# A change to a kernel

A Trainium2 kernel in Tile. Each change is traced through the code before it is run; then its result is given, and at the end why.

## The inputs

From the reference program:

~~~python
D_MODEL = 1024
BATCH = 1
SEQ = 1024
DEPTH = 2
CHUNK = 64
Q_BLOCK = 128
MIX_WIDTH = D_MODEL
SSM_WIDTH = MIX_WIDTH // 2
SSM_GROUP_CH = 16
SSM_GROUPS = SSM_WIDTH // SSM_GROUP_CH
SSM_STATE = 64
ATTN_WIDTH = MIX_WIDTH - SSM_WIDTH
DIFF_HEADS = 4
DIFF_V_DIM = ATTN_WIDTH // DIFF_HEADS
DIFF_QK_DIM = DIFF_V_DIM // 2
QK_WIDTH = DIFF_HEADS * 2 * DIFF_QK_DIM
ROT_DIM = DIFF_QK_DIM // 4
ROT_HALF = ROT_DIM // 2
ROPE_THETA = 500000.0
IN_WIDTH = SSM_WIDTH + 2 * QK_WIDTH + ATTN_WIDTH
FFN_DIM = 2816
CONV_WIDTH = 3
EPS = 1e-6
kernel_name = "hybrid_s5_diffattn_convffn_trunk"
~~~

The reference program's inputs, by name, type and shape:

~~~text
x: float32 [1, 1024, 1024]
positions: int32 [1, 1024]
norm_mix: float32 [2, 1024]
w_in: float32 [2, 1024, 2048]
ssm_lambda_re: float32 [2, 32, 64]
ssm_lambda_im: float32 [2, 32, 64]
ssm_log_step: float32 [2, 32]
ssm_b_re: float32 [2, 32, 64, 16]
ssm_b_im: float32 [2, 32, 64, 16]
ssm_c_re: float32 [2, 32, 16, 64]
ssm_c_im: float32 [2, 32, 16, 64]
ssm_d: float32 [2, 32, 16]
ssm_w_glu: float32 [2, 512, 1024]
ssm_norm: float32 [2, 512]
lambda_q1: float32 [2, 64]
lambda_k1: float32 [2, 64]
lambda_q2: float32 [2, 64]
lambda_k2: float32 [2, 64]
attn_subln: float32 [2, 128]
w_out: float32 [2, 1024, 1024]
norm_ffn: float32 [2, 1024]
w_up: float32 [2, 1024, 5632]
w_conv: float32 [2, 3, 5632]
b_conv: float32 [2, 5632]
w_down: float32 [2, 2816, 1024]
norm_final: float32 [1024]
~~~

## The kernel

This version passes the check below. Parts that the changes do not touch are left out, as marked.

~~~python
import math
from contextlib import ExitStack
import concourse.bass as bass
import concourse.tile as tile
from concourse import mybir
from concourse.masks import make_identity
from concourse._compat import with_exitstack
F32 = mybir.dt.float32
F32R = mybir.dt.float32r
BF16 = mybir.dt.bfloat16
I32 = mybir.dt.int32
AF = mybir.ActivationFunctionType
ALU = mybir.AluOpType
AX = mybir.AxisListType
MAGIC = 12582912.0
TWO_PI = 2.0 * math.pi
PARTS = [6.0, 0.25, 0.03125, 0.001953125]
PARTS.append(TWO_PI - sum(PARTS))
LN2_HI = 0.693359375
LN2_LO = math.log(2.0) - LN2_HI
RSQRT_SEED = float(0x5F3759DF + 0x40000000 - 0x00400000)
DEPTH = 2
D = 1024
T = 1024
SSM = 512
NG = 32
NH = 4
FFN = 2816
NF = FFN // 128
EPS = 1e-6
ROT_HALF = 8
ROPE_THETA = 500000.0
DENSE = [("hv", 0), ("h", 1), ("u", 0), ("u", 1), ("h", 2), ("v", 1), ("h", 3)]
INV_FREQ = [1.0, 0.1939227432012558, 0.03760603070259094, 0.007292664609849453, 0.0014142135623842478, 0.00027424818836152554, 5.3182957344688475e-05, 1.0313385246263351e-05]
LG = 19
SY = 8
MASK = -(2.0 ** 100)
NW = 9
PAIRS = [2, 2, 2, 3]
NPAIR = sum(PAIRS)
TAIL = list(range(2 * NPAIR, NF))
UP_ORDER = ["11", "12", "s2", "s1", "s3", "22", "s4"]
DN_ORDER = ["11", "12", "s2", "s3", "s1", "22", "s4"]
PARTNER = {"11": "11", "12": "21", "s4": "22", "22": "t4", "s1": "t1", "s2": "t2", "s3": "t3"}
@with_exitstack
def trunk_kernel(ctx: ExitStack, tc: tile.TileContext, A: dict, out: bass.AP, dbg: dict):
    nc = tc.nc
    V, G, PE, dma = nc.vector, nc.gpsimd, nc.tensor, nc.sync.dma_start
    x_in = A["x"][0]
    P4 = ctx.enter_context(tc.tile_pool(name="p4", bufs=49))
    PC = ctx.enter_context(tc.tile_pool(name="pc", bufs=1))
    PW = ctx.enter_context(tc.tile_pool(name="pw", bufs=1))
    MM = ctx.enter_context(tc.tile_pool(name="mm", bufs=2, space=bass.MemoryType.PSUM))
    SM = ctx.enter_context(tc.tile_pool(name="sm", bufs=2, space=bass.MemoryType.PSUM))
    BG = ctx.enter_context(tc.tile_pool(name="bg", bufs=2, space=bass.MemoryType.PSUM))
    DR = ctx.enter_context(tc.tile_pool(name="dr", bufs=1, space=bass.MemoryType.DRAM))
    def s4(name):
        return P4.tile([128, 1024], F32, tag="s4", name=name)
    def w4(name):
        return s4(name)
    def mmt(name):
        return MM.tile([128, 1024], F32, tag="mm", name=name)
    def smt(name):
        return SM.tile([128, 512], F32, tag="sm", name=name)
    def bgt(name):
        return BG.tile([128, 512], F32, tag="bg", name=name)
    def tiny(name, n=32):
        assert n <= 32
        return PW.tile([128, 32], F32, tag="tiny", bufs=13, name=name)[:, :n]
    def few(name, n):
        assert n <= 8
        return PW.tile([128, 8], F32, tag="few", bufs=8, name=name)[:, :n]
    def pair(name, n):
        assert n <= 2
        return PW.tile([128, 2], F32, tag="pair", bufs=14, name=name)[:, :n]
    def wk(name, n):
        assert n <= 256
        return PW.tile([128, 256], F32, tag="wk", bufs=2, name=name)[:, :n]
    def act(o, i, f, **kw):
        return nc.scalar.activation(o, i, f, **kw)
    def tt(o, a, b, op):
        V.tensor_tensor(o, a, b, op=op)
    def ts(o, a, s1, s2, op0, op1):
        V.tensor_scalar(o, a, s1, s2, op0, op1)
    def stt(o, a, s, b, op0, op1):
        return V.scalar_tensor_tensor(o, a, s, b, op0, op1)
    MUL, ADD, SUB = ALU.mult, ALU.add, ALU.subtract
    def show(name, src):
        if name in dbg:
            dma(dbg[name], src)
    class Tasks:
        def __init__(self):
            self.q, self.late = [], []
        def store(self, dst, src):
            self.late.append((dst, src))
        def flush(self):
            late, self.late = self.late, []
            for dst, src in late:
                dma(dst, src)
        def add(self, gen):
            e = [gen, 0]
            self.q.append(e)
            return e
        def step(self, e):
            if e[1] > 0:
                e[1] -= 1
                return
            n = next(e[0], self)
            if n is self:
                self.q.remove(e)
            else:
                e[1] = n or 0
        def tick(self):
            self.flush()
            for e in list(self.q):
                self.step(e)
        def finish(self, *es):
            es = es or self.q
            while any(e in self.q for e in es):
                self.tick()
    bg = Tasks()
    store = bg.store
    ident = PC.tile([128, 128], F32, name="ident")
    make_identity(nc, ident)
    cst = PC.tile([128, 4], F32, name="cst")
# ... lines 126 to 131 left out
    msk = PC.tile([128, 192], BF16, name="msk")
# ... lines 133 to 149 left out
        V.tensor_single_scalar(t.bitcast(I32), t.bitcast(I32), 23, op=ALU.logical_shift_left)
        stt(o, q, 1.0, t, ADD, MUL)
    def red2pi(r, th, n, times):
        src = th
        for _ in range(times):
            k = tiny("rd_k", n)
            ts(k, src, 1.0 / TWO_PI, MAGIC, MUL, ADD)
            ts(k, k, -MAGIC, None, ADD, ALU.bypass)
            for p in PARTS:
                stt(r, k, -p, src, MUL, ADD)
                src = r
        ts(r, r, math.pi, -math.pi, ALU.min, ALU.max)
    def sincos(s, c, r, n):
        a = tiny("sc_a", n)
        act(s, r, AF.Sin)
        act(a, r, AF.Abs)
        act(c, a, AF.Sin, scale=-1.0, bias=halfpi)
    def newton(y, ss, n, inv, eps):
        mh = few("nw_m", n)
        a = few("nw_a", n)
        ts(mh, ss, -0.5 * inv, -0.5 * eps, MUL, ADD)
        V.tensor_single_scalar(a.bitcast(I32), mh.bitcast(I32), 1, op=ALU.logical_shift_right)
        ts(y.bitcast(I32), a.bitcast(I32), -1.0, RSQRT_SEED, MUL, ADD)
        for it in range(3):
            if n == 1:
                stt(a, y, mh, y, MUL, MUL)
            else:
                tt(a, y, y, MUL)
                tt(a, a, mh, MUL)
            if it < 2:
                stt(y, a, 1.5, y, ADD, MUL)
            else:
                stt(a, a, 0.5, y, ADD, MUL)
                tt(y, y, a, ADD)
    def split(dst, src, eng):
        hi, lo = dst[:, 0:512], dst[:, 512:1024]
        act(hi.bitcast(F32R), src, AF.Copy)
        eng.tensor_tensor(lo.bitcast(F32R), src, hi, op=SUB)
        return hi.bitcast(F32R), lo.bitcast(F32R)
    class Ring:
        def __init__(self, alloc, depth, stages):
            self.alloc, self.depth, self.extra = alloc, depth, stages
            self.loads, self.nload, self.jobs, self.made, self.pos = [], 0, [], [], 0
            self.fences = []
            self.early, self.nearly = 2, 0
        def load(self, fn):
            self.loads.append([fn, None])
            return len(self.loads) - 1
        def job(self, need, fn, pre=None):
            self.jobs.append((need, fn, pre))
        def src(self, h):
            return self.loads[h][1]
        def upto(self, n):
            while self.nload < min(n, len(self.loads)):
                e = self.loads[self.nload]
                e[1] = e[0]()
                self.nload += 1
        def pump(self, n):
            stop = min([len(self.jobs)] + self.fences[:1])
            while len(self.made) < min(n, stop):
# ... lines 210 to 218 left out
                self.upto(need + 1 + self.extra)
        def take(self, n=1):
            self.pump(self.pos + max(n, self.depth))
            r = self.made[self.pos:self.pos + n]
            self.pos += n
            return r
    class Seven:
        def __init__(self, ring, kind, srcs, need, eng):
            self.ring, self.kind, self.srcs, self.need, self.eng = ring, kind, srcs, need, eng
            self.tmp, self.v = None, {}
        def block(self, name):
            h, c = self.srcs[name]
            return self.ring.src(h)[:, c:c + 512]
        def job(self, need, name):
            def pre():
                self.v[name] = self.value(name)
            self.ring.job(need, lambda d: split(d, self.v.pop(name), self.eng(name)), pre)
        def value(self, name):
# ... lines 237 to 256 left out
            elif name == "t3":
                v = b("12")
                e.tensor_tensor(v, b("22"), v, op=SUB)
            elif name == "s4":
                v = b("12")
                e.tensor_tensor(v, v, self.tmp[:, 512:1024], op=SUB)
            else:
                v = b("21")
                e.tensor_tensor(v, self.tmp[:, 512:1024], v, op=SUB)
            return v
        def spill(self, dst):
            todo, summed, rounded = list(DN_ORDER), None, None
            while todo or summed or rounded:
                if rounded:
                    (n, v, d), rounded = rounded, None
                    self.eng(n).tensor_tensor(d[:, 512:1024].bitcast(F32R), v, d[:, 0:512], op=SUB)
                    store(dst[n], d)
                if summed:
                    (n, v), summed = summed, None
                    d = s4("ao")
                    act(d[:, 0:512].bitcast(F32R), v, AF.Copy)
                    rounded = n, v, d
                if todo:
                    n = todo.pop(0)
                    summed = n, self.value(n)
                yield
    class Held:
        def __init__(self, *tiles):
            self.tiles = tiles
        def src(self, h):
            return self.tiles[h]
    W = Ring(w4, NW, 2)
    A7 = Ring(lambda n: s4("a" + n), 8, 2)
    def wcols(w, k0, kn, c0, n):
        return w[k0 * 128:(k0 + kn) * 128, c0:c0 + n].rearrange("(k p) n -> p k n", p=128)
# ... lines 292 to 295 left out
            def load(k=k):
                st = s4("st")
                v = st.rearrange("p (k n) -> p k n", k=m)
                for src, c0 in parts:
                    dma(v[:, :, c0:c0 + src.shape[2]], src[:, k:k + m, :])
                return st
# ... lines 302 to 305 left out
    def take_plain(kn, n):
        per = 512 // n
        r = []
        for hi, lo in W.take(kn // per):
            for q in range(per):
                r.append((hi[:, q * n:q * n + n], lo[:, q * n:q * n + n]))
        return r
    def tile_load(src, name):
        def load():
            st = s4(name)
            dma(st if len(src.shape) == 2 else st.rearrange("p (k n) -> p k n", k=src.shape[1]), src)
            return st
        return load
    for l in range(DEPTH):
        w = A["w_in"][l]
        for kind, i in [(c, i) for kind, i in DENSE for c in kind]:
            if kind == "u":
                plain([(wcols(w, 0, 8, 256 * i, 256), 0)])
            elif kind == "v":
                plain([(wcols(w, 0, 8, 1536 + 256 * i, 256), 0)])
            else:
                plain([(wcols(w, 0, 8, 512 + 128 * i, 128), 0), (wcols(w, 0, 8, 1024 + 128 * i, 128), 128)])
        w = A["ssm_w_glu"][l]
# ... lines 329 to 333 left out
        sv = []
        for f in range(NF):
            h = [W.load(tile_load(wcols(A["w_up"][l], 0, 8, 128 * f + FFN * n, 128), "wu")) for n in range(2)]
            src = {"11": (h[0], 0), "12": (h[0], 512), "21": (h[1], 0), "22": (h[1], 512)}
            sv.append(Seven(W, "s", src, h[1], lambda name: G))
        order = [(f, n) for f in (0, 1) for n in UP_ORDER[:2]] + [(f, n) for f in (0, 1) for n in UP_ORDER[2:]]
        order += [(f, n) for f in range(2, NF) for n in UP_ORDER]
        W.fences.append(len(W.jobs) + len(UP_ORDER) + 2)
        for f, n in order:
            sv[f].job(sv[f].srcs["11" if n in ("11", "12") else "22"][0], n)
        W.fences.append(len(W.jobs))
        p0 = 0
        for np_ in PAIRS:
            sv = []
            for p in range(p0, p0 + np_):
                h = [W.load(tile_load(A["w_down"][l][128 * (2 * p + o):128 * (2 * p + o) + 128, :], "wd"))
                     for o in range(2)]
                src = {"11": (h[0], 0), "12": (h[0], 512), "21": (h[1], 0), "22": (h[1], 512)}
                sv.append(Seven(W, "t", src, h[1], lambda name: G))
            for n in DN_ORDER:
                for q in range(np_):
                    sv[q].job(sv[q].srcs["11" if n == "11" else "22"][0], PARTNER[n])
            p0 += np_
        for f in TAIL:
            h = W.load(tile_load(A["w_down"][l][128 * f:128 * f + 128, :], "wd"))
            for q in range(2):
                W.job(h, lambda d, h=h, q=q: split(d, W.src(h)[:, 512 * q:512 * q + 512], G))
    def mm3(o, l, r, first, last, go_on=False):
        PE.matmul(o, l[0], r[0], start=first, stop=False, skip_group_check=go_on)
        PE.matmul(o, l[0], r[1], start=False, stop=False, skip_group_check=go_on)
        PE.matmul(o, l[1], r[0], start=False, stop=last, skip_group_check=go_on)
    class Pieces:
        def __init__(self, name, kt, tn):
            self.name, self.kt, self.tn, self.t = name, kt, tn, {}
            assert kt * tn == 1024
        def tile(self, k, c):
            key = (k // self.kt, c // self.tn)
            if key not in self.t:
                self.t[key] = tuple(s4(f"{self.name}{q}") for q in "hl")
            return self.t[key]
        def put(self, k, kn, c, n, src, view=lambda v: v, eng=V):
            hi, lo = (view(t.rearrange("p (k n) -> p k n", k=self.kt)
                           [:, k % self.kt:k % self.kt + kn, c % self.tn:c % self.tn + n])
                      for t in self.tile(k, c))
            act(hi.bitcast(F32R), src, AF.Copy)
            eng.tensor_tensor(lo.bitcast(F32R), src, hi, op=SUB)
        def get(self, k, c, n):
            return tuple(t.bitcast(F32R).rearrange("p (k n) -> p k n", k=self.kt)
                         [:, k % self.kt, c % self.tn:c % self.tn + n] for t in self.tile(k, c))
        def tok(self, k, t):
            return self.get(k, 128 * t, 128)
    def gbc(src, name):
        g = s4(name)
        dma(g, src.partition_broadcast(128))
        return g
    squares, scaled, copies = [], [], []
    def norm_rows(xs, g, os):
        n = len(xs)
        ss, y = few("ss", n), few("rstd", n)
        for i, (x, o) in enumerate(zip(xs, os)):
            squares.append(act(o, x, AF.Square, accum_out=ss[:, i:i + 1]))
        newton(y, ss, n, 1.0 / D, EPS)
        for i, (x, o) in enumerate(zip(xs, os)):
            scaled.append(stt(o, x, y[:, i:i + 1], g, MUL, MUL))
    def turned(hs, k):
        n = 128 * len(hs)
        ps = bgt("nt")
        for q in range(2):
            for i, hn in enumerate(hs):
                PE.transpose(ps[:, q * n + 128 * i:q * n + 128 * i + 128],
                             hn[:, (k + q) * 128:(k + q + 1) * 128], ident)
        return ps[:, :2 * n].rearrange("p (k n) -> p k n", k=2)
    def norm_to(xs, g, H, ts_):
        hs = [s4("hn") for _ in xs]
        norm_rows(xs, g, hs)
        yield 1
        for k in range(0, 8, 2):
            H.put(k, 2, 128 * ts_[0], 128 * len(hs), turned(hs, k))
            if k % 4 == 2:
                yield
    cosr = PC.tile([128, 8, 8], F32, name="cosr")
    sinr = PC.tile([128, 8, 8], F32, name="sinr")
    def rope_tables():
        pos_i = tiny("pos_i", 8).bitcast(I32)
        dma(pos_i, A["positions"][0].rearrange("(t p) -> p t", p=128))
        pos_f = tiny("pos_f", 8)
        V.tensor_copy(pos_f, pos_i)
        frq = tiny("frq", 8)
        for i in range(ROT_HALF):
            G.memset(frq[:, i:i + 1], INV_FREQ[i])
        for h in range(2):
            th, r = tiny("th"), tiny("r")
            tt(th.rearrange("p (t f) -> p t f", f=8), frq.unsqueeze(1).to_broadcast([128, 4, 8]),
               pos_f[:, 4 * h:4 * h + 4].unsqueeze(2).to_broadcast([128, 4, 8]), MUL)
            red2pi(r, th, 32, 2)
            sincos(sinr[:, 4 * h:4 * h + 4, :].rearrange("p t f -> p (t f)"),
                   cosr[:, 4 * h:4 * h + 4, :].rearrange("p t f -> p (t f)"), r, 32)
    ud = [DR.tile([8, 128, 128], F32, name=f"ud{i}") for i in range(2 * 4)]
    yd = [DR.tile([128, 1024], F32, name=f"yd{i}") for i in range(2 * 4)]
    xm = [DR.tile([128, 1024], F32, name=f"xm{i}") for i in range(8)]
    gd = [[DR.tile([128, 1024], F32, name=f"gd{l}_{f}") for f in range(NF)] for l in range(2)]
    xd = [DR.tile([128, 1024], F32, name=f"xd{i}") for i in range(8)]
    ad = [[{n: DR.tile([128, 1024], F32, name=f"ad{l}_{p}_{n}") for n in DN_ORDER} for p in range(NPAIR)]
          for l in range(2)]
    pk = [[DR.tile([128, 512], F32, name=f"pk{l}_{b}") for b in range(16)] for l in range(2)]
    rt = [[[DR.tile([128, 1024], F32, name=f"rt{l}_{q}_{i}") for i in range(2)] for q in range(4)] for l in range(2)]
    pw1 = [[DR.tile([128, 384], F32, name=f"pw{l}_{b}") for b in range(16)] for l in range(2)]
    od = [[DR.tile([128, 1024], F32, name=f"od{l}_{h}") for h in range(NH)] for l in range(2)]
    kd = [[DR.tile([16, 8, 256], F32, name=f"kd{l}_{o}") for o in range(4)] for l in range(2)]
    def clear_kd():
        zero = s4("zero")
        G.memset(zero[0:16], 0.0)
        for l in range(2):
            for o in range(4):
                dma(kd[l][o][:, :, 0:128], zero[0:16].rearrange("p (g n) -> p g n", g=8))
    def s5_prelude(l, P):
        rw, pt, dt_ = s4("rw"), s4("pt"), s4("D8")
        def row(src, c):
            r = rw[0:32, c:c + 128]
            dma(r[:, 0:64], src)
            dma(r[:, 64:128], src)
            return r
        iota, ii = dt_[:, 512:640], dt_[:, 640:768].bitcast(I32)
        G.iota(ii, pattern=[[1, 128]], base=0, channel_multiplier=0)
        V.tensor_copy(iota, ii)
        rows_ = row(A["ssm_lambda_re"][l], 0), row(A["ssm_lambda_im"][l], 128)
        st = tiny("st")
        dma(st, A["ssm_log_step"][l].partition_broadcast(128))
        Xt, cnt = s4("X"), s4("cn")
        X = Xt.rearrange("p (s g c) -> p s g c", s=2, c=16)
        for s, nm in ((0, "ssm_b_re"), (1, "ssm_b_im")):
            src = A[nm][l].rearrange("g p c -> p g c")
            dma(X[0:64, s], src)
            dma(X[64:128, 1 - s], src)
        cn = cnt[:, 0:768].rearrange("p (o q n) -> p o q n", o=4, q=3)
        for q, nm in ((0, "ssm_c_re"), (1, "ssm_c_im"), (2, "ssm_c_re")):
            dma(cn[:, :, q, :], A[nm][l].rearrange("(o g) c p -> (g c) o p", o=4))
        D8 = dt_[0:16, 0:512]
        dma(D8, A["ssm_d"][l].rearrange("g c -> (g c)").partition_broadcast(16))
        yield 2
        ps = bgt("lrp")
        for i in range(2):
            PE.transpose(ps[:, 32 * i:32 * i + 32], rows_[i], ident[0:32, 0:32])
        lr, li = tiny("lrt"), tiny("lit")
        act(lr, ps[:, 0:32], AF.Copy)
        act(li, ps[:, 32:64], AF.Copy)
        step, mag = tiny("step"), tiny("mag")
        pexp(step, st, 32)
# ... lines 482 to 488 left out
        XC = XCt.rearrange("p (s g c) -> p s g c", s=2, c=16)
        for h in range(2):
            ps = bgt("ct")
            for o in range(2):
                PE.transpose(ps[:, 128 * o:128 * o + 128], cnt[:, 192 * (2 * h + o):192 * (2 * h + o) + 128], ident)
                PE.transpose(ps[:, 256 + 128 * o:384 + 128 * o],
                             cnt[:, 192 * (2 * h + o) + 64:192 * (2 * h + o) + 192], ident)
            act(XCt[:, 256 * h:256 * h + 256], ps[:, 0:256], AF.Copy)
            act(XCt[:, 512 + 256 * h:768 + 256 * h], ps[:, 256:512], AF.Copy, scale=nsgn)
        th, r = tiny("th"), tiny("r")
        tt(th, step, li, MUL)
# ... lines 500 to 503 left out
        f8 = tiny("f8")
        ts(f8, r, 8.0 / TWO_PI, None, MUL, ALU.bypass)
        k = tiny("f8k")
        ts(k, f8, MAGIC, -MAGIC, ADD, ADD)
        tt(f8, f8, k, SUB)
        fh, fl = pt[:, 704:736], pt[:, 736:768]
        c17 = 1.5 * 2.0 ** (23 - 17)
        ts(fh, f8, c17, -c17, ADD, ADD)
        tt(fl, f8, fh, SUB)
        P["rot"] = bg.add(s5_rotations(l, fh, fl, iota))
        Ar, Ai = (pt[:, c:c + 288].rearrange("p (t g) -> p t g", g=32) for c in (0, 288))
        G.memset(Ar[:, 0, :], 1.0)
# ... lines 516 to 518 left out
        mag8 = PW.tile([128, 32], F32, tag="mag8", bufs=2, name="mag8")
        tt(mag8, mag, mag, MUL)
        tt(mag8, mag8, mag8, MUL)
        tt(mag8, mag8, mag8, MUL)
        den, t1, t2, t3 = tiny("den"), tiny("t1"), tiny("t2"), tiny("t3")
        tt(t1, lr, lr, MUL)
        tt(t2, li, li, MUL)
        tt(den, t1, t2, ADD)
        V.reciprocal(den, den)
        am1 = tiny("am1")
        ts(am1, Ar[:, 1, :], -1.0, None, ADD, ALU.bypass)
        yield
        fq = pt[:, 576:704].rearrange("p (i g) -> p i g", g=32)
        tt(t1, am1, lr, MUL)
        tt(t2, Ai[:, 1, :], li, MUL)
        tt(t1, t1, t2, ADD)
# ... lines 535 to 556 left out
        Yt, tb = s4("Y"), s4("yb")
        Y = Yt.rearrange("p (s g c) -> p s g c", s=2, c=16)
        t4 = tb.rearrange("p (s g c) -> p s g c", s=2, c=16)
# ... lines 560 to 587 left out
    def s5_tables(l, P):
        Ar, Ai, XC, Y, D8 = (P[k] for k in ("Ar", "Ai", "XC", "Y", "D8"))
        def first(b):
            g2 = slice(2 * b, 2 * b + 2)
            ws = s4("ws")
# ... lines 593 to 616 left out
        def second(b, W4, Gt, wg):
# ... lines 618 to 625 left out
            W1 = PW.tile([128, 2, 192], F32, tag="W1", bufs=3, name="W1")
# ... lines 627 to 633 left out
        held = []
# ... lines 635 to 642 left out
    def s5_run(l, mag8, more, ready):
        quads, batches = {}, {}
        def load_quad(r):
            if r > 7:
                return
            UT = s4("UT")
            o, g4 = r // 2, slice(4 * (r % 2), 4 * (r % 2) + 4)
            dma(UT[:, 512:1024].rearrange("p (g m) -> p g m", g=4),
                ud[4 * l + o].rearrange("g p m -> p g m")[:, g4])
            for j in range(8):
                dma(UT[16 * j:16 * j + 16, 0:512].rearrange("p (g m) -> p g m", g=4),
                    kd[l][o][:, g4, (8 - j) * 16:(8 - j) * 16 + 128])
            quads[r] = UT
        def load_batch(b):
            if b > 15:
                return
            C = s4("C")
            for i in range(2):
                dma(C[:, 256 * i:256 * i + 256], rt[l][b // 4][i][:, 256 * (b % 4):256 * (b % 4) + 256])
            dma(C[:, 512:1024], pk[l][b])
            W1 = PW.tile([128, 2, 192], F32, tag="W1", bufs=3, name="W1m")
            dma(W1.rearrange("p g n -> p (g n)"), pw1[l][b])
            batches[b] = C, W1
        def states(b):
            C, W1 = batches[b]
            UT = quads[b // 2]
# ... lines 669 to 684 left out
        def results(b):
            C, _ = batches.pop(b)
# ... lines 687 to 730 left out
    def lam_of(l, P):
        P["nl"] = nl = PW.tile([128, 1], F32, tag="nl", bufs=2, name="nl")
        P["gs"] = gs = PW.tile([128, 128], F32, tag="gs", bufs=1, name="gs")
        yield 4
        L = wk("lamv", 256).rearrange("p (v d) -> p v d", v=4)
# ... lines 736 to 745 left out
        V.tensor_reduce(out=s, in_=L[:, 0:2, :], axis=AX.X, op=ADD)
# ... lines 747 to 751 left out
        t1, t2 = v[:, :, :, 0:8], v[:, :, :, 8:16]
# ... lines 753 to 766 left out
        lo, up = slice(0, 64), slice(64, 128)
        for half in range(2):
# ... lines 769 to 791 left out
    class Attend:
        def __init__(self, l, qk, done, P):
            self.l, self.qk, self.done, self.P = l, qk, done, P
            self.ops, self.v, self.live, self.fin, self.at, self.merged = {}, {}, {}, set(), 0, 0
        def prepare(self):
            for h in range(NH):
                while ("h", h) not in self.done or self.at < 8 * h - 3:
                    yield
                qr, kr = self.qk.pop(h)
                for t in (qr, kr):
                    rotary(t)
                yield
                self.ops[h] = yield from head_operands(qr, kr)
# ... lines 805 to 832 left out
        def weigh(self, h, i):
            n = 128 * (i + 1)
            p, s = self.live[h, i]
            r = pair("ar", 2)
            V.reciprocal(r, s)
            cf = pair("acf", 1)
            stt(cf, s[:, 0:1], self.P["nl"], r[:, 1:2], MUL, MUL)
            stt(p[0][:, :n], p[1][:, :n], cf, p[0][:, :n], MUL, ADD)
            self.live[h, i] = p[0], r
        def turn(self, h, i):
            p, r = self.live[h, i]
            wT = s4("wT")
            for b0 in range(0, i + 1, 4):
                bn = min(4, i + 1 - b0)
                ps = bgt("wt")
                for b in range(bn):
                    c = (b0 + b) * 128
                    PE.transpose(ps[:, 128 * b:128 * b + 128], p[:, c:c + 128], ident)
                act(wT[:, 128 * b0:128 * (b0 + bn)], ps[:, :128 * bn], AF.Copy)
            self.live[h, i] = wT, r
        def values(self, h, i):
            wT, r = self.live.pop((h, i))
            v = self.v[h]
            if i == 0:
                self.oh = s4("oh")
            if i % 4 == 0:
                self.ss = few("oss", 4)
            po = bgt("po")[:, 0:128]
            for b in range(i + 1):
                PE.matmul(po, wT[:, 128 * b:128 * b + 128], v[:, 128 * b:128 * b + 128],
                          start=b == 0, stop=b == i)
            j = wk("oj", 128)
            act(j, po, AF.Square, scale=r[:, 0:1], accum_out=self.ss[:, i % 4:i % 4 + 1])
            ts(self.oh[:, 128 * i:128 * i + 128], po, r[:, 0:1], None, MUL, ALU.bypass)
        def norm(self, h, half):
            y = few("orstd", 4)
            newton(y, self.ss, 4, 1.0 / 128, EPS)
            for i in range(4):
                o = self.oh[:, 512 * half + 128 * i:512 * half + 128 * i + 128]
                stt(o, o, y[:, i:i + 1], self.P["gs"], MUL, MUL)
            cols = slice(512 * half, 512 * half + 512)
            store(od[self.l][h][:, cols], self.oh[:, cols])
# ... lines 875 to 902 left out
            def load(j):
                if j < len(order) and order[j] in self.fin and j not in got:
                    h, half = order[j]
                    got[j] = s4("ohm")[:, 0:512]
                    dma(got[j], od[self.l][h][:, 512 * half:512 * half + 512])
# ... lines 908 to 924 left out
    def gelu_of(l, n, yls):
        yield 1
        yls[n] = s4("yl")
        dma(yls[n], yd[4 * l + n])
        yield 2
        act(yls[n], yls[n], AF.Gelu_apprx_tanh)
    def gelu_split(yls, Y, free):
        while not free():
            yield
        for half in range(2):
            for n in range(4):
                v = yls[n].rearrange("p (j m) -> p m j", j=8)
                Y.put(n, 1, 512 * half, 512, v[:, 64 * half:64 * half + 64, :],
                      lambda w: w[:, 0, :].rearrange("p (m j) -> p m j", j=8))
                if n % 2:
                    yield
    def glu(l, Y, M, att):
# ... lines 942 to 944 left out
        zt = lambda t: z[t // 2][:, 512 * (t % 2):512 * (t % 2) + 512]
        def rows_out(tp):
            ss, y = few("gss", 2), few("gy", 2)
            j = s4("gj")
# ... lines 949 to 963 left out
        for a in range(2):
            w = take_plain(4, 512)
            for t in range(8):
# ... lines 967 to 971 left out
                stt(zt(t)[:, 256 * a:256 * a + 256], th, 1.0, ps[:, 0:256], ADD, MUL)
                bg.tick()
                if a == 1 and t % 2:
                    turned_out.append(bg.add(rows_out(t // 2)))
                if a == 1 and t == 3:
                    bg.add(att.merge(M))
        return turned_out
    def conv_tables(l, P):
        n = s4("cvn")[0:44, 0:512].rearrange("p (j n) -> p j n", j=4)
        for j in range(3):
            dma(n[:, j, :], A["w_conv"][l, j].rearrange("(t p) -> t p", p=128))
        dma(n[:, 3, :], A["b_conv"][l].rearrange("(t p) -> t p", p=128))
        yield 2
        ps = bgt("cv")
        for j in range(4):
            PE.transpose(ps[:, 44 * j:44 * j + 44], n[:, j, :], ident[0:44, 0:44])
        c = PW.tile([128, 4, 44], F32, tag="cv", name="cv")
        act(c.rearrange("p j t -> p (j t)"), ps[:, 0:176], AF.Copy)
        P["cv"] = c
    H = Pieces("hT", 2, 512)
    xts = []
    for t in range(8):
        xts.append(s4("xt"))
        dma(xts[-1], x_in[128 * t:128 * t + 128, :])
        if t == 1:
# ... lines 997 to 1001 left out
    for ts_ in ([0], [1], [2, 3], [4, 5], [6, 7]):
        e = norm_to([xts[t] for t in ts_], gm, H, ts_)
        next(e)
        if ts_[0] in (0, 2):
            with tc.issue_after(squares[-1].ins):
                W.pump(4 + 2 * ts_[0])
        for e in e0, e:
            if e is e0 or ts_[-1] == 7:
                for _ in e:
                    pass
        e0 = e
    def scratch():
        yield SY
        clear_kd()
        with tc.issue_after(scaled[-1].ins), tc.issue_after(copies[-1].ins):
            rope_tables()
    bg.add(scratch())
    tabs = [{}, {}]
    def tables(l):
        yield from s5_prelude(l, tabs[l])
        yield from s5_tables(l, tabs[l])
    for l in range(DEPTH):
        def chans(i):
            w = take_plain(8, 256)
            for n in range(2):
                ue = s4("ue")
                for half in range(2):
                    ps = smt("u")
                    for k in range(8):
                        mm3(ps, tuple(v[:, 128 * n:128 * n + 128] for v in w[k]),
                            H.get(k, 512 * half, 512), k == 0, k == 7)
                        if k == 3:
                            bg.tick()
                    act(ue.rearrange("p (j m) -> p j m", j=8)[:, :, 64 * half:64 * half + 64],
                        ps.rearrange("p (m j) -> p j m", j=8), AF.Copy)
                    bg.tick()
                for g in range(8):
                    store(ud[4 * l + 2 * i + n][g].rearrange("(j c) m -> c j m", c=16),
                        ue[16 * g:16 * g + 16].rearrange("p (j m) -> p j m", j=8))
        def rows(*units):
            ws = [take_plain(8, 256) for _ in units]
            for tp in range(4):
                for (dst, key), w in zip(units, ws):
                    ps = smt("rw")
                    for s in range(2):
                        for k in range(8):
                            mm3(ps[:, 256 * s:256 * s + 256], H.tok(k, 2 * tp + s), w[k], k == 0, k == 7)
                        if s == 0:
                            bg.tick()
                    for a in range(2):
                        copies.append(act(dst[a].rearrange("p (t n) -> p t n", t=8)[:, 2 * tp:2 * tp + 2, :],
                                          ps.rearrange("p (t n) -> p t n", t=2)[:, :, 128 * a:128 * a + 128],
                                          AF.Copy))
                    done.add(key + (tp,))
                    bg.tick()
        done = set()
        qk = {}
        tab = bg.add(tables(l))
        bg.add(lam_of(l, tabs[l]))
        Y = Pieces("yT", 2, 512)
        att = Attend(l, qk, done, tabs[l])
        def ssm():
            while ("u", 0) not in done or tab in bg.q or tabs[l]["rot"] in bg.q:
                yield
            yls = {}
            gel = []
            yield from s5_run(l, tabs[l]["mag8"], lambda: ("u", 1) in done,
                              lambda n: gel.append(bg.add(gelu_of(l, n, yls))))
            yield
            yield from gelu_split(yls, Y, lambda: ("h", 3, 1) in done and not any(e in bg.q for e in gel))
        ssm_e = bg.add(ssm())
        bg.add(att.prepare())
        att_e = bg.add(att.run())
        for kind, i in DENSE:
            if kind == "u":
                chans(i)
            else:
                if "h" in kind:
                    qk[i] = [s4("qr"), s4("kr")]
                if "v" in kind:
                    vs = [s4("vs"), s4("vs")]
                rows(*[({"h": qk.get(i), "v": vs}[c], (c, i)) for c in kind])
                if "v" in kind:
                    for a in range(2):
                        att.v[2 * i + a] = vs[a]
                if (kind, i) == ("h", 2):
                    cv_e = bg.add(conv_tables(l, tabs[l]))
            done.update((c, i) for c in kind)
        bg.finish(ssm_e)
        bg.finish(cv_e)
        cv = tabs[l]["cv"]
        M = Pieces("mT", 4, 256)
        turned_out = glu(l, Y, M, att)
        X = []
        for t in range(8):
            xt = s4(f"xr{t}")
            dma(xt, x_in[128 * t:128 * t + 128, :] if l == 0 else xd[t])
            X.append(xt)
        gf = gbc(A["norm_ffn"][l], "gf")
        B = {n: Pieces("b" + n, 2, 512) for n in PARTNER.values()}
        def norm_ffn(tp):
            rows_ = X[2 * tp:2 * tp + 2]
            hs = [s4("hn") for _ in rows_]
            norm_rows(rows_, gf, hs)
            for s in range(2):
                dma(xm[2 * tp + s], rows_[s])
            yield 1
            c, half = 256 * (tp % 2), tp // 2
            sums = G if tp == 2 else V
            def old(n, k, q):
                return B[n].tile(k, c)[q].rearrange("p (k n) -> p k n", k=2)[:, :, c:c + 256]
            def three(k):
                ta, tb = s4("ta"), s4("tb")
                x1, x2, x3 = (v.rearrange("p (k n) -> p k n", k=2)
                              for v in (ta[:, 0:512], ta[:, 512:1024], tb[:, 0:512]))
                p12, p22 = turned(hs, k), turned(hs, k + 4)
                act(x3, p12, AF.Copy)
                tt(x1, p12, old("11", k, 0), SUB)
                tt(x1, x1, old("11", k, 1), SUB)
                tt(x2, p22, x1, SUB)
                tt(x3, p22, x3, SUB)
                B["t2"].put(k, 2, c, 256, x2)
                B["t1"].put(k, 2, c, 256, x1)
                B["t3"].put(k, 2, c, 256, x3)
                B["22"].put(k, 2, c, 256, p22)
                return x2
            if half == 0:
                for k in (0, 2):
                    for n in ("11", "21"):
                        B[n].put(k, 2, c, 256, turned(hs, k + 4 * (n == "21")))
                    yield
                return
            xs = []
            for k in (0, 2, 4, 6):
                if k < 4:
                    xs.append(three(k))
                if k > 2:
                    B["t4"].put(k - 4, 2, c, 256, xs[(k - 4) // 2], eng=sums)
                if 0 < k < 6:
                    for q in range(2):
                        sums.tensor_tensor(xs[k // 2 - 1], xs[k // 2 - 1], old("21", k - 2, q), op=SUB)
                yield
        def out_product(ps, k0, w, t):
            for k in range(4):
                mm3(ps, M.tok(k0 + k, t), w[k], k == 0, k == 3)
        for i in range(2):
            w = take_plain(4, 512)
            for t in range(8):
                while turned_out[t // 2] in bg.q:
                    bg.tick()
                if i == 0:
                    ps = smt("wo")
                else:
                    if t % 2 == 0:
                        wide = mmt("wo")
                    ps = wide[:, 512 * (t % 2):512 * (t % 2) + 512]
                out_product(ps, 0, w, t)
                xs = X[t][:, 512 * i:512 * i + 512]
                tt(xs, xs, ps, ADD)
                bg.tick()
        w = [take_plain(4, 512) for _ in range(2)]
        for t in range(8):
            while att.merged < 4 + 4 * (t // 4):
                bg.tick()
            ps = mmt("wo")
            for i in range(2):
                out_product(ps[:, 512 * i:512 * i + 512], 4, w[i], t)
                if i == 0:
                    bg.tick()
            tt(X[t], X[t], ps, ADD)
            bg.tick()
            if t % 2:
                e = norm_ffn(t // 2)
                next(e)
                bg.add(e)[1] = 2
        def product(o, n, first):
            w = W.take()[0]
            for k in range(4):
                mm3(o, tuple(v[:, 128 * k:128 * k + 128] for v in w), B[PARTNER[n]].get(k, 0, 512),
                    first and k == 0, k == 3, not first)
        def conv(n, f, u, wide):
            ft = f + NF * n
            c = mmt(f"c{n}") if wide else s4(f"c{n}")
            act(c, u, AF.Identity, scale=cv[:, 2, ft:ft + 1], bias=cv[:, 3, ft:ft + 1])
            stt(c[:, 1:], u[:, :1023], cv[:, 1, ft:ft + 1], c[:, 1:], MUL, ADD)
            stt(c[:, 2:], u[:, :1022], cv[:, 0, ft:ft + 1], c[:, 2:], MUL, ADD)
            return c
        def up(f):
            a, b = smt("upa"), bgt("upb")
            u0, u1 = s4("u0"), s4("u1")
            lo, hi = slice(0, 512), slice(512, 1024)
            product(a, "11", True)
            act(u0[:, lo], a, AF.Copy)
            bg.tick()
            if f == NF - 1:
                W.fences.pop(0)
                W.depth = NW
                W.pump(W.pos + NW)
                A7.pump(A7.pos + 2)
            product(b, "12", True)
            tt(u0[:, lo], u0[:, lo], b, ADD)
            bg.tick()
            yield
            product(a, "s2", False)
            act(u0[:, hi], a, AF.Copy)
            bg.tick()
            c = bgt("upc")
            product(c, "s1", True)
            bg.tick()
            product(a, "s3", False)
            act(u1[:, lo], a, AF.Copy)
            tt(u1[:, hi], u1[:, lo], c, ADD)
            bg.tick()
            d = bgt("upd")
            product(d, "22", True)
            tt(u1[:, lo], u1[:, lo], d, SUB)
            bg.tick()
            product(c, "s4", False)
            tt(u0[:, hi], u0[:, hi], c, ADD)
            last = f == NF - 1
            bg.add(gate(f, u0, u1, not last))[1] = LG if last else 1
            bg.tick()
        def gate(f, u0, u1, wide):
            cv1 = conv(1, f, u1, wide)
            yield
            cv0 = conv(0, f, u0, wide)
            yield 1
            g = s4("g")
            act(g, cv0, AF.Silu)
            yield
            tt(g, g, cv1, MUL)
            if f >= 2 * NPAIR:
                store(gd[l][f], g)
                return
            gs_.append(g)
            if f % 2:
                g0, g1 = gs_
                gs_.clear()
                sv = Seven(Held(g0, g1), "s", {"11": (0, 0), "21": (0, 512), "12": (1, 0), "22": (1, 512)},
                           None, lambda name: V)
                yield
                yield from sv.spill(ad[l][f // 2])
        def fetch(src):
            def fn(d):
                dma(d, src)
                return d[:, 0:512].bitcast(F32R), d[:, 512:1024].bitcast(F32R)
            return fn
        p0 = 0
        for np_ in PAIRS:
            for n in DN_ORDER:
                for p in range(p0, p0 + np_):
                    A7.job(-3, fetch(ad[l][p][n]))
            p0 += np_
        for f in TAIL:
            h = A7.load(tile_load(gd[l][f], "g"))
            for q in range(2):
                A7.job(h, lambda d, h=h, q=q: split(d, A7.src(h)[:, 512 * q:512 * q + 512], V))
        gs_ = []
        W.depth = 7
        ups = [up(0), up(1)]
        for e in ups:
            next(e)
        bg.finish()
        W.fences.pop(0)
        for f in range(NF):
            e = ups[f] if f < 2 else up(f)
            for _ in e:
                pass
        last = l == DEPTH - 1
        X = {}
        def residual(t):
            if t not in X:
                X[t] = s4(f"xf{t}")
                dma(X[t], xm[t])
            return X[t]
        for np_ in PAIRS:
            chain = None
            for n in DN_ORDER:
                As, Bs = A7.take(np_), W.take(np_)
                if n == "11" and not X:
                    for t in range(4):
                        residual(t)
                if n in ("11", "s1"):
                    chain = [mmt("dnc"), mmt("dnc")]
                for t in range(4):
                    if n in ("12", "22"):
                        o = (smt if t % 2 else bgt)("dn")
                    else:
                        o = chain[t // 2][:, 512 * (t % 2):512 * (t % 2) + 512]
                    for q in range(np_):
                        mm3(o, tuple(v[:, 128 * t:128 * t + 128] for v in As[q]), Bs[q],
                            n in ("11", "12", "22", "s1") and q == 0, q == np_ - 1,
                            n in ("s2", "s3", "s4"))
                    xa = residual(t)
                    xb = xa if n in ("11", "12", "s2", "s4") else residual(t + 4)
                    lo, hi = slice(0, 512), slice(512, 1024)
                    if n in ("11", "12"):
                        tt(xa[:, lo], xa[:, lo], o, ADD)
                    elif n in ("s2", "s4"):
                        tt(xa[:, hi], xa[:, hi], o, ADD)
                    elif n == "s1":
                        tt(xb[:, hi], xb[:, hi], o, ADD)
                    elif n == "22":
                        tt(xb[:, lo], xb[:, lo], o, SUB)
                    else:
                        x2 = xb.rearrange("p (i n) -> p i n", i=2)
                        tt(x2, x2, o.unsqueeze(1).to_broadcast([128, 2, 512]), ADD)
                bg.tick()
        H = Pieces("hT", 2, 512)
        gn = gbc(A["norm_final"] if last else A["norm_mix"][l + 1], "gn")
        def finish_rows(rows):
            if last:
                os_ = [s4("o") for _ in rows]
                norm_rows([X[t] for t in rows], gn, os_)
                for o, t in zip(os_, rows):
                    dma(out[0, 128 * t:128 * t + 128, :], o)
                yield
            else:
                for t in rows:
                    store(xd[t], X[t])
                yield from norm_to([X[t] for t in rows], gn, H, rows)
        As, Bs = A7.take(2 * len(TAIL)), W.take(2 * len(TAIL))
        for t in range(8):
            for i in range(2):
                ps = (smt if t % 2 else bgt)("dn")
                for q in range(len(TAIL)):
                    mm3(ps, tuple(v[:, 128 * (t % 4):128 * (t % 4) + 128] for v in As[2 * q + t // 4]),
                        Bs[2 * q + i], q == 0, q == len(TAIL) - 1)
                xs = X[t][:, 512 * i:512 * i + 512]
                tt(xs, xs, ps, ADD)
                bg.tick()
            if last and t >= 6:
                bg.add(finish_rows([t]))
            elif t % 2:
                bg.add(finish_rows([t - 1, t]))
        bg.finish()
_INS = ["x", "positions", "norm_mix", "w_in", "ssm_lambda_re", "ssm_lambda_im", "ssm_log_step",
# ... lines 1339 to 1341 left out
def kernel(**inputs):
# ... lines 1343 to 1346 left out
    from concourse.bass_utils import run_bass_kernel_spmd as _run
    nc = _bacc.Bacc("TRN2", target_bir_lowering=False, num_devices=1)
    arrays, args = {}, {}
    for name in _INS:
        a = _np.ascontiguousarray(inputs[name])
        arrays[f"in_{name}_dram"] = a
        args[name] = nc.dram_tensor(f"in_{name}_dram", a.shape, _mybir.dt.from_np(a.dtype), kind="ExternalInput").ap()
    o = nc.dram_tensor("out_0_dram", (1, T, D), F32, kind="ExternalOutput").ap()
# ... lines 1355 to 1359 left out
~~~

## The check

Each version is built for the chip and then run in the instruction-level simulator with its race detector on. The run must end, and the outputs must be finite and agree with the reference within bounds. A version can fail by a data race, a semaphore race, a deadlock, NaN or inf, wrong values, a read of memory that it has not written, or a refusal by the build. The simulator fills memory that was never written with NaN and refuses most reads of bytes that still belong to an earlier tile. Tile gives a tile its slot at its first write; tiles of one tag take their slots in the order in which the code first writes them, while other ready work may be reordered; a deadlock over slots is found when the kernel is built.

## Change 1, to the kernel above

~~~diff
--- before.py
+++ after.py
@@ -387,17 +387,22 @@
         dma(g, src.partition_broadcast(128))
         return g
     squares, scaled, copies = [], [], []
-    def norm_rows(xs, g, os):
+    def norm_square(x, o, ss, i):
+        squares.append(act(o, x, AF.Square, accum_out=ss[:, i:i + 1]))
+    def norm_scale(xs, g, os, ss):
         n = len(xs)
-        ss, y = few("ss", n), few("rstd", n)
-        for i, (x, o) in enumerate(zip(xs, os)):
-            squares.append(act(o, x, AF.Square, accum_out=ss[:, i:i + 1]))
+        y = few("rstd", n)
         newton(y, ss, n, 1.0 / D, EPS)
         for i, (x, o) in enumerate(zip(xs, os)):
             scaled.append(stt(o, x, y[:, i:i + 1], g, MUL, MUL))
-    def turned(hs, k):
+    def norm_rows(xs, g, os):
+        ss = few("ss", len(xs))
+        for i, (x, o) in enumerate(zip(xs, os)):
+            norm_square(x, o, ss, i)
+        norm_scale(xs, g, os, ss)
+    def turned(hs, k, ps=None):
         n = 128 * len(hs)
-        ps = bgt("nt")
+        ps = ps or bgt("nt")
         for q in range(2):
             for i, hn in enumerate(hs):
                 PE.transpose(ps[:, q * n + 128 * i:q * n + 128 * i + 128],
@@ -1099,47 +1104,44 @@
             X.append(xt)
         gf = gbc(A["norm_ffn"][l], "gf")
         B = {n: Pieces("b" + n, 2, 512) for n in PARTNER.values()}
+        held = {}
         def norm_ffn(tp):
-            rows_ = X[2 * tp:2 * tp + 2]
-            hs = [s4("hn") for _ in rows_]
-            norm_rows(rows_, gf, hs)
+            rows_, (hs, ss) = X[2 * tp:2 * tp + 2], held[tp]
+            norm_scale(rows_, gf, hs, ss)
             for s in range(2):
                 dma(xm[2 * tp + s], rows_[s])
-            yield 1
-            c, half = 256 * (tp % 2), tp // 2
-            sums = G if tp == 2 else V
-            def old(n, k, q):
-                return B[n].tile(k, c)[q].rearrange("p (k n) -> p k n", k=2)[:, :, c:c + 256]
-            def three(k):
-                ta, tb = s4("ta"), s4("tb")
-                x1, x2, x3 = (v.rearrange("p (k n) -> p k n", k=2)
-                              for v in (ta[:, 0:512], ta[:, 512:1024], tb[:, 0:512]))
-                p12, p22 = turned(hs, k), turned(hs, k + 4)
-                act(x3, p12, AF.Copy)
-                tt(x1, p12, old("11", k, 0), SUB)
-                tt(x1, x1, old("11", k, 1), SUB)
-                tt(x2, p22, x1, SUB)
-                tt(x3, p22, x3, SUB)
-                B["t2"].put(k, 2, c, 256, x2)
-                B["t1"].put(k, 2, c, 256, x1)
-                B["t3"].put(k, 2, c, 256, x3)
-                B["22"].put(k, 2, c, 256, p22)
-                return x2
-            if half == 0:
+            c = 256 * (tp % 2)
+            lo, hi = slice(0, 512), slice(512, 1024)
+            def put(n, src):
+                ps = mmt("nt") if tp > 1 else None
                 for k in (0, 2):
-                    for n in ("11", "21"):
-                        B[n].put(k, 2, c, 256, turned(hs, k + 4 * (n == "21")))
+                    B[n].put(k, 2, c, 256, turned(src, k, ps and ps[:, 256 * k:256 * k + 512]))
+            if tp < 2:
+                yield 2
+                for n, v in (("11", lo), ("21", hi)):
+                    put(n, [h[:, v] for h in hs])
                     yield
                 return
-            xs = []
-            for k in (0, 2, 4, 6):
-                if k < 4:
-                    xs.append(three(k))
-                if k > 2:
-                    B["t4"].put(k - 4, 2, c, 256, xs[(k - 4) // 2], eng=sums)
-                if 0 < k < 6:
-                    for q in range(2):
-                        sums.tensor_tensor(xs[k // 2 - 1], xs[k // 2 - 1], old("21", k - 2, q), op=SUB)
+            ol = held.pop(tp - 2)[0]
+            del held[tp]
+            yield 1 if tp == 2 else 4
+            ex = s4("hx")
+            e = [ex[:, lo], ex[:, hi]]
+            for o, h, t2 in zip(ol, hs, e):
+                tt(o[:, lo], h[:, lo], o[:, lo], SUB)
+                tt(t2, h[:, hi], o[:, lo], SUB)
+            for o, h, t2 in zip(ol, hs, e):
+                tt(h[:, lo], h[:, hi], h[:, lo], SUB)
+            if tp == 2:
+                yield 1
+            for o, h, t2 in zip(ol, hs, e):
+                tt(o[:, hi], t2, o[:, hi], SUB)
+            yield 0 if tp == 2 else 2
+            src = {"t1": [o[:, lo] for o in ol], "t2": e, "t3": [h[:, lo] for h in hs],
+                   "t4": [o[:, hi] for o in ol], "22": [h[:, hi] for h in hs]}
+            for group in (("t2", "t1", "t3", "t4", "22") if tp == 2 else (("t2",), ("t1", "t3"), ("t4",), ("22",))):
+                for n in ((group,) if tp == 2 else group):
+                    put(n, src[n])
                 yield
         def out_product(ps, k0, w, t):
             for k in range(4):
@@ -1169,15 +1171,18 @@
                 if i == 0:
                     bg.tick()
             tt(X[t], X[t], ps, ADD)
+            if t % 2 == 0:
+                held[t // 2] = [s4("hn"), s4("hn")], few("ss", 2)
+            hs, ss = held[t // 2]
+            norm_square(X[t], hs[t % 2], ss, t % 2)
             bg.tick()
             if t % 2:
                 e = norm_ffn(t // 2)
-                next(e)
-                bg.add(e)[1] = 2
-        def product(o, n, first):
-            w = W.take()[0]
+                bg.add(e)[1] = next(e)
+        def product(o, n, first, w=None, c=0, cn=512):
+            w = w or W.take()[0]
             for k in range(4):
-                mm3(o, tuple(v[:, 128 * k:128 * k + 128] for v in w), B[PARTNER[n]].get(k, 0, 512),
+                mm3(o[:, c:c + cn], tuple(v[:, 128 * k:128 * k + 128] for v in w), B[PARTNER[n]].get(k, c, cn),
                     first and k == 0, k == 3, not first)
         def conv(n, f, u, wide):
             ft = f + NF * n
@@ -1188,8 +1193,7 @@
             return c
         def up(f):
             a, b = smt("upa"), bgt("upb")
-            u0, u1 = s4("u0"), s4("u1")
-            lo, hi = slice(0, 512), slice(512, 1024)
+            u0, lo = s4("u0"), slice(0, 512)
             product(a, "11", True)
             act(u0[:, lo], a, AF.Copy)
             bg.tick()
@@ -1202,22 +1206,29 @@
             tt(u0[:, lo], u0[:, lo], b, ADD)
             bg.tick()
             yield
-            product(a, "s2", False)
-            act(u0[:, hi], a, AF.Copy)
-            bg.tick()
-            c = bgt("upc")
-            product(c, "s1", True)
-            bg.tick()
-            product(a, "s3", False)
-            act(u1[:, lo], a, AF.Copy)
-            tt(u1[:, hi], u1[:, lo], c, ADD)
-            bg.tick()
-            d = bgt("upd")
-            product(d, "22", True)
-            tt(u1[:, lo], u1[:, lo], d, SUB)
-            bg.tick()
-            product(c, "s4", False)
-            tt(u0[:, hi], u0[:, hi], c, ADD)
+            u1 = s4("u1")
+            c = d = None
+            ws = W.take(5) if f == 0 else [None] * 5
+            for q, qn in ((0, 256), (256, 256)) if f == 0 else ((0, 512),):
+                v, x, y = slice(q, q + qn), slice(q, q + qn), slice(512 + q, 512 + q + qn)
+                product(a, "s2", False, ws[0], q, qn)
+                act(u0[:, y], a[:, v], AF.Copy)
+                bg.tick()
+                c = c or bgt("upc")
+                product(c, "s1", True, ws[1], q, qn)
+                bg.tick()
+                product(a, "s3", False, ws[2], q, qn)
+                act(u1[:, x], a[:, v], AF.Copy)
+                tt(u1[:, y], u1[:, x], c[:, v], ADD)
+                bg.tick()
+                d = d or bgt("upd")
+                product(d, "22", True, ws[3], q, qn)
+                tt(u1[:, x], u1[:, x], d[:, v], SUB)
+                bg.tick()
+                product(c, "s4", False, ws[4], q, qn)
+                tt(u0[:, y], u0[:, y], c[:, v], ADD)
+                if f == 0:
+                    bg.tick()
             last = f == NF - 1
             bg.add(gate(f, u0, u1, not last))[1] = LG if last else 1
             bg.tick()
@@ -1261,9 +1272,11 @@
         ups = [up(0), up(1)]
         for e in ups:
             next(e)
+        for e in ups[0]:
+            pass
         bg.finish()
         W.fences.pop(0)
-        for f in range(NF):
+        for f in range(1, NF):
             e = ups[f] if f < 2 else up(f)
             for _ in e:
                 pass
~~~

### Trace

**Step 1. Inventory, in diff order.**
- `norm_rows` splits into `norm_square` and `norm_scale`; tag `few` (8 slots), lists `squares` and `scaled`. `turned` may take a PSUM view instead of `bgt`.
- `norm_ffn`: `held` carries `hs, ss`. The combinations are formed on token rows before transposing. For tp 2 and 3 the transposes use `mmt` (2 slots of 2 banks); a new `hx` takes tag `s4` (49 slots).
- Last `wo` loop: each `X[t]` is squared at once; the norm task's delay is `next(e)`.
- `product` gains `w, c, cn`. `up(0)` runs in two column halves with `W.take(5)`; `u1` is made later.
- The rest of `up(0)` is emitted before `bg.finish()`; the main loop begins at f = 1.

**Step 2. The new names.**
`held[t // 2] = [s4("hn"), s4("hn")], few("ss", 2)` runs at even t. Both squares (t, t+1) write `hs[0]`, `hs[1]`, `ss[:, 0:1]` and `ss[:, 1:2]` before `next(e)` reads `ss` in `norm_scale`. Each square follows the last `tt(X[t], X[t], ps, ADD)`. In `bg.add(e)[1] = next(e)` the right side runs first, so the scaling and the `xm` DMAs are emitted there. tp 2 pops 0 and deletes 2; tp 3 pops 1 and deletes 3. All keys exist.

**Step 3. Is the algebra the same?**
Before: x1 = p12 − old11, x2 = p22 − x1, x3 = p22 − p12, t4 = x2 − old21. Now:
- `tt(o[:, lo], h[:, lo], o[:, lo], SUB)` gives x1.
- t2 = `h[:, hi]` − x1 gives x2.
- `h[:, lo]` becomes hi − lo, which is x3, after x1 has used it.
- `o[:, hi]` becomes x2 − old21.

The `src` map sends them to t1, t2, t3, t4 and 22. Transposition commutes with subtraction. The old rows are unrounded instead of hi+lo pieces, which is no worse. Outputs coincide exactly with an input, in fp32 SBUF, on the vector engine.

**Step 4. Are tp 0 rows overwritten too early?**
tp 0 enters after t = 1 with delay 2. The ticks of t = 2 use the delay; those of t = 3 put "11" and "21". tp 1 likewise finishes its puts in t = 5. tp 2 first modifies tp 0's rows at t = 6. The transposes come first in the code, so the tracked write-after-read dependency holds.

**Step 5. Do B's columns exist when `up(0)` reads them?**
This is the dangerous part, since `bg.finish()` no longer precedes it. Ticks are numbered from t = 6.

tp 2 starts with delay 1. Tick 1 decrements; tick 2 forms x1, x2, x3 and yields 1; tick 3 decrements; tick 4 forms t4 and yields 0. tp 3 is then added with delay 4.
- `next(up(0))`: tick 5 puts t2, tick 6 puts t1.
- `next(up(1))`: tick 7 puts t3, tick 8 puts t4. tp 3 reaches 0.
- First half of `up(0)`: s2 reads t2. Tick 9 puts 22 for tp 2, then tp 3 forms all its combinations and yields 2.
- s1 reads t1, tick 10; s3 reads t3, tick 11. Product "22" reads t4; tick 12 puts tp 3's t2. s4 reads 22; the `if f == 0` tick 13 puts t1 and t3.
- Second half: s2 reads t2 columns 256:512 (tick 12). Tick 14 puts t4. s1 reads t1 (tick 13). Tick 15 puts 22. s3 reads t3, "22" reads t4 (14), s4 reads 22 (15).

Every read follows its write. The margin is one step for t2, so this is fitted tightly but right. "11" and "21" were complete by t = 5.

**Step 6. Weight order and fence.**
After the two opening pairs the jobs are f = 0's `UP_ORDER[2:]`: s2, s1, s3, 22, s4, the order of `ws[0..4]`. The fence is base + 7 + 2 = base + 9. Position is base + 4, so `W.take(5)` needs exactly base + 9. The list is full. Part of `pump` is left out, but its `while` limit is printed. f = 1 then takes its own five after the fence is popped.

**Step 7. PSUM bits in split columns.**
The Trainium skill's PSUM page says a starting matmul clears the bits of its whole bank over the written quadrants, leaving data. In `a`, only "11" starts, over 512 columns; s2 and s3 add on both halves with bits still set. In `c`, s1 starts on 0:256 and s4 adds there; only then does s1 start on 256:512, followed by its s4. The first half needs no further accumulation, and its readers come earlier in the code. `d` has one closed product per half. No open sum is cleared. A read of one half next to a matmul write in the same bank is a collision hazard, but Tile serializes same-bank pairs of two engines within a tensor.

**Step 8. PSUM slots.**
SM holds a0 and a1; nothing else asks for it until f = 2, by which time a0 is done. BG sees b0, b1, c, d: c follows b0's `tt`, d follows b1's, both already emitted. Could a background `bgt` wait behind c and d? tp 3 uses `mmt`, and tp 0 and 1 are finished. The left-out attention merge must have reached `merged` 8 at t = 4, and `turned_out` was awaited. MM: each put closes its tile; gate(0) takes two only after tick 15. No cycle appears.

**Step 9. Shapes.**
`ps[:, 256 * k:256 * k + 512]` gives 0:512 and 512:1024, one bank each. `turned` on 512-wide rows reads up to (2+1+1)·128 = 512. `get(k, 256, 256)` stays within tn = 512. `x` and `y` tile `u1` as 0:256, 512:768, 256:512, 768:1024. `c or bgt(...)` rests on tile truthiness, which nothing printed contradicts.

**Step 10. s4 slots.**
In the first half of `up(0)`, about: 28 B, 5 for tp 3, u0, u0, u1, 5 weights, f = 1's two loads and a temporary, giving 44 of 49. At t = 3, about: X 6, hs 4, B 8, M 6, weights 13, staging 6, gf 1, giving 44 plus merge tiles, which are left out. No excess is visible; a total cannot be formed exactly. In `few`, ss, rstd and two Newton tiles fit 8.

**Step 11. Weighing.**
No fault was found. The riskiest access is the second half's `product(a, "s2", ...)` on columns 256:512, closed by tick 12 through `yield 0 if tp == 2 else 2` and the `("t2",)` group. Remaining doubt is slot pressure around the hidden merge. The forecast is that the version should pass.

Verdict before the run: it passes the check (chance of passing: 84 in 100).

### Result

The version passed the check. It also gave the right result on a Trainium2 chip.

## Why change 1 passed

A near version deadlocked:

~~~text
DeadlockException: Deadlock detected!
Tile nt_6855 (needed by I-6856, InstMatmult from kernel.py::408) is waiting for a slot of tag 'bg' of pool 'bg' (bufs=2); all of that tag's slots are held by upc_6814, upd_6841.
If the tiles on a line above must be live at the same time, raise bufs= for their tag or give some of them another tag.
  line 1367, in kernel: with _tile.TileContext(nc) as tc:
~~~

From that version to this one:

~~~diff
--- before.py
+++ after.py
@@ -401,7 +401,7 @@
             norm_square(x, o, ss, i)
         norm_scale(xs, g, os, ss)
-    def turned(hs, k):
+    def turned(hs, k, ps=None):
         n = 128 * len(hs)
-        ps = bgt("nt")
+        ps = ps or bgt("nt")
         for q in range(2):
             for i, hn in enumerate(hs):
@@ -1114,6 +1114,7 @@
             lo, hi = slice(0, 512), slice(512, 1024)
             def put(n, src):
+                ps = mmt("nt") if tp > 1 else None
                 for k in (0, 2):
-                    B[n].put(k, 2, c, 256, turned(src, k))
+                    B[n].put(k, 2, c, 256, turned(src, k, ps and ps[:, 256 * k:256 * k + 512]))
             if tp < 2:
                 yield 2
~~~

The change emits the rest of `up(0)` before `bg.finish()`, so the last norm task (tp 3) still transposes while `up(0)` holds `c` and `d`. Both are `bgt` tiles, both stay live across the two column halves, and tag `bg` has `bufs=2`. In the near version `turned` took its own `bgt("nt")`. Its message says so: `nt_6855` waits for a `bg` slot, and `upc_6814` and `upd_6841` hold both. By the tick count this is likely the t2 put of tp 3, right after the first half of product "22"; the message names only the tiles and `I-6856`.

The wait cannot end. `c` is free only after the second half's s1 and s4, `d` after the second half's "22". Those read columns 256:512 of t1, t4 and 22, which tp 3 fills from later `nt` tiles queued behind `nt_6855` in the same tag.

`ps = mmt("nt") if tp > 1 else None` moves these transposes to tag `mm`. Its slots are freed by the put's own reads, the scalar copy and the vector subtraction, and `gate` asks for them only after both halves. The deciding rule comes from the message: when all slots of a tag are held, a further tile of that tag gets one only when an earlier tile is released.

In the kernel before the change, `bg.finish()` ran before `c` and `d` existed, which kept `bgt("nt")` safe.

The trace in hindsight. Step 8 decided it: it asked whether a background `bgt` could wait behind `c` and `d`, and closed it with `mmt`. Step 5's tick table, recounted, is right: t2 at tick 12, t1 and t3 at 13, t4 at 14, 22 at 15, each before its second-half read.

Step 3 is false in "Outputs coincide exactly with an input": `tt(t2, h[:, hi], o[:, lo], SUB)` writes `hx`, which is neither input; the other three subtractions do coincide.

Step 10's weights and staging counts were estimates resting on the left-out `pump` and `merge`, and step 9's `c or bgt(...)` rested on builder behaviour. The pass settles these doubts for the build and simulator; the right result on a Trainium2 chip was also reported.

To carry over. When work is moved ahead of a drain of background tasks, list the tiles it holds live across its ticks and, where all slots of a tag are held, check that no pending task needs a slot of that tag to produce what releases them.
